# A change to a kernel

A Trainium2 kernel in raw Bass. Each change is traced through the code before it is run; then its result is given, and at the end why.

## The inputs

From the reference program:

~~~python
D_MODEL = 1024
BATCH = 1
SEQ = 256
DEPTH = 2
CTX_LEN = 256
GRID_W = 64
N_MIXERS = 3
NORM_EPS = 1e-6
F32 = jnp.float32
RW_HEAD = 64
RW_HEADS = D_MODEL // RW_HEAD
RW_DECAY_LORA = max(32, int(round(1.8 * D_MODEL ** 0.5 / 32)) * 32)
RW_AAA_LORA = max(32, int(round(1.8 * D_MODEL ** 0.5 / 32)) * 32)
RW_MV_LORA = max(32, int(round(1.3 * D_MODEL ** 0.5 / 32)) * 32)
RW_GATE_LORA = max(32, int(round(0.6 * D_MODEL ** 0.8 / 32)) * 32)
RW_LN_EPS = 64e-5
HY_ORDER = 2
HY_SHORT = 3
HY_EMB = 33
HY_BANDS = (HY_EMB - 1) // 2
HY_FILTER_HIDDEN = 64
HY_INNER_MLPS = 2
HY_FAST_DECAY = 0.3
HY_SLOW_DECAY = 1.5
HY_TARGET = 1e-2
MLA_HEADS = 16
MLA_NOPE = 64
MLA_ROPE = 32
MLA_V = 64
MLA_Q_LORA = 384
MLA_KV_LORA = 256
MLA_SCALE = (MLA_NOPE + MLA_ROPE) ** -0.5
MLA_Q_BLOCK = 128
ROPE_BASE = 10000.0
MOE_GROUPS = 4
MOE_PER_GROUP = 8
MOE_EXPERTS = MOE_GROUPS * MOE_PER_GROUP
MOE_TOPK = 2
MOE_HIDDEN = 512
MOE_ROWS = 256
~~~

The reference program's inputs, by name, type and shape:

~~~text
x: float32 [1, 256, 1024]
c: float32 [1, 1024]
ctx: float32 [1, 256, 1024]
c_ctx: float32 [1024]
ada_w: float32 [2, 1024, 6144]
ada_b: float32 [2, 6144]
norm_g: float32 [2, 2, 1024]
final_g: float32 [1024]
rw_mix: float32 [1, 6, 1024]
rw_wrkv: float32 [1, 3, 1024, 1024]
rw_wo: float32 [1, 1024, 1024]
rw_w0: float32 [1, 2, 1024]
rw_w1: float32 [1, 2, 1024, 64]
rw_w2: float32 [1, 2, 64, 1024]
rw_a0: float32 [1, 2, 1024]
rw_a1: float32 [1, 2, 1024, 64]
rw_a2: float32 [1, 2, 64, 1024]
rw_g1: float32 [1, 1024, 160]
rw_g2: float32 [1, 160, 1024]
rw_kk: float32 [1, 1024]
rw_ka: float32 [1, 1024]
rw_rk: float32 [1, 16, 64]
rw_lnw: float32 [1, 1024]
rw_lnb: float32 [1, 1024]
rw_v0: float32 [0, 1024]
rw_v1: float32 [0, 1024, 32]
rw_v2: float32 [0, 32, 1024]
hy_w_in: float32 [1, 1024, 3072]
hy_b_in: float32 [1, 3072]
hy_conv_w: float32 [1, 3, 3072]
hy_conv_b: float32 [1, 3072]
hy_f_w1: float32 [1, 33, 64]
hy_f_b1: float32 [1, 64]
hy_f_freq: float32 [1, 64]
hy_f_wi: float32 [1, 2, 64, 64]
hy_f_bi: float32 [1, 2, 64]
hy_f_w3: float32 [1, 64, 4096]
hy_skip: float32 [1, 2, 1024]
hy_w_out: float32 [1, 1024, 1024]
hy_b_out: float32 [1, 1024]
mla_w_down: float32 [0, 1024, 672]
mla_q_norm: float32 [0, 384]
mla_kv_norm: float32 [0, 256]
mla_w_uq: float32 [0, 384, 1536]
mla_w_ukv: float32 [0, 256, 2048]
mla_w_o: float32 [0, 1024, 1024]
moe_router: float32 [2, 1024, 36]
moe_router_b: float32 [2, 36]
moe_w_gate: float32 [2, 32, 1024, 512]
moe_w_up: float32 [2, 32, 1024, 512]
moe_w_down: float32 [2, 32, 512, 1024]
~~~

## The kernel

This version passes the check below. Parts that the changes do not touch are left out, as marked.

~~~python
import math
from contextlib import ExitStack
import numpy as np
import concourse.bass as bass
from concourse import mybir
F32 = mybir.dt.float32
I32 = mybir.dt.int32
U32 = mybir.dt.uint32
ALU = mybir.AluOpType
ACT = mybir.ActivationFunctionType
AX = mybir.AxisListType
P = 128
D = 1024
L = 256
KT = D // P
TT = L // P
NORM_EPS = 1e-6
EXPERTS, GROUPS, PER_GROUP, HIDDEN = 32, 4, 8, 512
CAP = 64
HK = HIDDEN // P
EXTRA = 8
PAIRS = EXPERTS // 2
def constants():
# ... lines 24 to 34 left out
    for n in range(7):
        b = 2 ** n
        same = (r // (2 * b) == c // (2 * b))
        parts[f"low{n}"] = same & (r % (2 * b) >= b) & (c % (2 * b) < b)
        parts[f"up{n}"] = parts[f"low{n}"].T
    parts["iota"] = np.broadcast_to(c, (P, P))
    at, cols = {}, 0
    for name, m in parts.items():
        at[name] = cols
        cols += P
    return at, np.concatenate([np.asarray(m, np.float32) for m in parts.values()], 1)
CONST_AT, CONST_ARRAY = constants()
N_CONST = CONST_ARRAY.shape[1]
class Shared:
    def __init__(self, nc, ctx, arena_cols):
        self.nc, self.ctx = nc, ctx
        self.const = ctx.enter_context(nc.sbuf_tensor("const", [P, N_CONST], F32))
        self.x_res = ctx.enter_context(nc.sbuf_tensor("x_res", [P, TT, D], F32))[:, :, :]
        self.cond = ctx.enter_context(nc.sbuf_tensor("cond", [P, KT], F32))[:, :]
        self.arena = ctx.enter_context(nc.sbuf_tensor("arena", [P, arena_cols], F32))
        self.banks = ctx.enter_context(nc.psum_tensor("banks", [P, 8, 512], F32))
        self.psum = [self.banks[:, b] for b in range(8)]
        self.cols = arena_cols
        self.at = 0
        self.sems = []
    def c(self, name, width=P, rows=P):
        return self.const[0:rows, CONST_AT[name]:CONST_AT[name] + width]
    def sem(self, name):
        self.sems.append(self.nc.alloc_semaphore(name=name))
        return self.sems[-1]
# ... lines 65 to 68 left out
    def take(self, *shape):
        n = int(np.prod(shape))
        assert self.at + n <= self.cols, (self.at, n, self.cols)
        v = self.arena[:, self.at:self.at + n]
        self.at += n
        names = " ".join(f"a{i}" for i in range(len(shape)))
        if len(shape) > 1:
# ... lines 76 to 135 stand in the diff
    OPS = PIECES * KT
    def __init__(self, s, ins, mods):
        self.s, self.ins, self.mods = s, ins, mods
        self.acc = [s.take(512), s.take(384), s.take(384)]
        self.ring = [s.take(512) for _ in range(self.RING)]
        self.bias, self.row = s.take(512), s.take(512)
        self.w_in = [s.sem(f"later_w_in{k}") for k in range(self.RING)]
        self.bias_in, self.used, self.row_out = (s.sem(n) for n in ("later_b_in", "later_used", "later_out"))
# ... lines 144 to 146 left out
    def columns(self, m, piece):
        if piece == 0:
            return 0, m.at(512, FIRST)
# ... lines 150 to 153 left out
    def load(self, sp, m):
        ada = self.ins["ada_w"].rearrange("l (p t) n -> l p t n", t=KT)
        for k in range(self.OPS):
            piece, t = divmod(k, KT)
            layer, cols = self.place(m, piece)
            if not (m.first and k < self.RING):
                sp.wait_ge(self.used, m.at(self.OPS, k - self.RING + 1))
            if t == 0:
                sp.dma_start(self.bias[0:1, 0:self.width(piece)], self.ins["ada_b"][layer, cols].unsqueeze(0)).then_inc(self.bias_in, 16)
            sp.dma_start(self.ring[k % self.RING][:, 0:self.width(piece)], ada[layer, :, t, cols]).then_inc(self.w_in[k % self.RING], 16)
    def accumulate(self, dve, m, k, wait_summed):
# ... lines 165 to 168 left out
        if t == 0:
            dve.wait_ge(self.bias_in, m.at(16 * self.PIECES, 16 * (piece + 1)))
            if not m.first:
                wait_summed(piece)
        dve.wait_ge(self.w_in[k % self.RING], m.at(16 * (self.OPS // self.RING), 16 * (k // self.RING + 1)))
        add = self.bias[:, 0:self.width(piece)] if t == 0 else acc
        dve.scalar_tensor_tensor(acc, w, self.s.cond[:, t:t + 1], add, ALU.mult, ALU.add).then_inc(self.used, 1)
    def total(self, pe, m, piece, bank):
        pe.wait_ge(self.used, m.at(self.OPS, KT * (piece + 1)))
        return pe.matmul(bank[0:1, 0:self.width(piece)], self.s.c("ones")[:, 0:1], self.acc[piece][:, 0:self.width(piece)], start=True, stop=True)
RW_LORA = 64
RW_GATE = 160
HEAD = 64
RW_LN_EPS = 64e-5
TOK = 2 * L
CH = D // P
HALF_DECAY = math.exp(-0.5)
class RwkvTensors:
    def __init__(self, s):
        s.at = 0
        self.xk, self.xv = s.take(KT, TOK), s.take(KT, TOK)
        self.xr = s.take(KT, L)
        self.wl, self.al = s.take(TOK), s.take(TOK)
        self.gl = s.take(2, L)
        self.oT = s.take(CH, L)
        self.chv = s.take(9, CH)
        self.after = s.at
def rwkv_inputs(s, r, ins, mods):
    nc = s.nc
    s.at = r.after
    hT = s.take(KT * 2, L + 2)
    xx = s.take(KT * 2, L)
    xw, xa = s.take(KT, TOK), s.take(KT, TOK)
    xg = s.take(KT, L)
    w1, a1 = s.take(KT, 2, RW_LORA), s.take(KT, 2, RW_LORA)
    g1 = s.take(KT, RW_GATE)
    ctxn = xw.rearrange("p (i a) b -> p i (a b)", i=4)[:, 0:TT]
    xn = xa.rearrange("p (i a) b -> p i (a b)", i=4)[:, 0:TT]
    xx_n = xx.rearrange("p (i a) b -> p i (a b)", i=4)[:, 2:4]
    junk = xx.rearrange("p a b -> p (a b)")[:, 0:D]
    rows = xg.rearrange("p a b -> p (a b)")[:, 0:P]
# ... lines 210 to 244 stand in the diff
                act.drain()
# ... lines 246 to 254 stand in the diff
            act.wait_ge(lora_done, 1)
            act.activation(r.wl, s.psum[0][:, :], ACT.Tanh)
            act.wait_ge(lora_done, 2)
            act.activation(r.al, s.psum[1][:, :], ACT.Copy)
            act.wait_ge(lora_done, 3)
            act.activation(r.gl[:, 0], s.psum[2][:, 0:L], ACT.Sigmoid)
            act.activation(r.gl[0:RW_GATE - P, 1], s.psum[2][0:RW_GATE - P, L:2 * L], ACT.Sigmoid)
        @block.tensor
        def _(pe):
            pe.wait_ge(rows_in, 9 * 16)
# ... lines 265 to 271 stand in the diff
                mm.then_inc(xnT_done, 1)
            pe.wait_ge(w_in, 5 * 16)
            pe.wait_ge(hT_ready, 2 * KT)
            for n, (w, x, bank) in enumerate(((w1, xw, 0), (a1, xa, 1))):
                pe.wait_ge(mixed, n + 1)
                for t in range(KT):
                    mm = pe.matmul(s.psum[bank][:, :], w[:, t].rearrange("p a b -> p (a b)"), x[:, t], start=(t == 0), stop=(t == KT - 1))
                mm.then_inc(lora_done, 1)
            pe.wait_ge(mixed, 3)
            for t in range(KT):
                pe.matmul(s.psum[2][:, 0:L], g1[:, t, 0:P], xg[:, t], start=(t == 0), stop=(t == KT - 1))
            for t in range(KT):
                mm = pe.matmul(s.psum[2][0:RW_GATE - P, L:2 * L], g1[:, t, P:RW_GATE], xg[:, t], start=(t == 0), stop=(t == KT - 1))
            mm.then_inc(lora_done, 1)
        @block.vector
# ... lines 287 to 298 stand in the diff
            dve.reciprocal(stat, stat)
            dve.drain()
# ... lines 301 to 322 stand in the diff
INV = 2 * (LEVELS - 1)
USES = ("v_tok", "b_tok0", "k_tok0", "b_tok1", "k_tok1", "w0", "w1", "a0", "a1", "rows", "k", "norm", "later0", "rg", "v",
        "later1", "later2", "spare")
FIRST_USES = ("w0", "w1", "a0", "a1", "k", "norm", "rg", "v")
class BlockIndex:
    def __init__(self, q, scale, offset):
        self.q, self.scale, self.offset = q, scale, offset
# ... lines 330 to 338 left out
    def first(self):
        return self.q is None and self.offset == 0
    @property
    def last(self):
        return self.q is None and self.offset == CH - 1
# ... lines 344 to 354 left out
def over_blocks(eng, before, body, after):
    before(BlockIndex(None, 0, -1))
    body(BlockIndex(None, 0, 0))
    with eng.Fori(0, CH // 2 - 1) as q:
        body(BlockIndex(q, 2, 1))
        body(BlockIndex(q, 2, 2))
    body(BlockIndex(None, 0, CH - 1))
    after(BlockIndex(None, 0, CH))
def rwkv_heads(s, r, ins, mods):
    nc = s.nc
    s.at = r.after
# ... lines 366 to 373 left out
    A = [[s.take(TOK) for _ in range(2)] for _ in range(2)]
# ... lines 375 to 409 left out
    (w_in, open_done, open_read, cv_ready, sq_ready, dec_ready, ex_ready,
     kk_ready, kd_ready, bon_ready, feat_ready, prod_done, prod_read, lm_ready, x0_ready,
     xt0_done, xt0_ready, ln_ready, z_done, z_ready, x_done, x_ready, g_done, gs_ready,
     u_done, us_ready, hy_done, h_ready, yvar, yroot, yn_ready, o_done, pool_step) = (s.sem(n) for n in names)
    IB, CB = (2, 3), 7
# ... lines 415 to 423 left out
    with nc.Block(name="rwkv_heads", no_gpsimd_drain=True) as block:
        @block.sync
        def _(sp):
            col = [ins["rw_wrkv"][0, n].rearrange("(p t) c -> p t c", t=KT) for n in range(3)]
            low = [ins["rw_w2"][0].rearrange("z r c -> (z r) c"), ins["rw_a2"][0].rearrange("z r c -> (z r) c"),
                   ins["rw_g2"][0, 0:P], ins["rw_g2"][0, P:RW_GATE]]
            def load(at):
                for n in range(3):
                    sp.dma_start(wkv[n], col[n][:, :, at]).then_inc(w_in, 16)
                sp.dma_start(w2, low[0][:, at]).then_inc(w_in, 16)
                sp.dma_start(a2, low[1][:, at]).then_inc(w_in, 16)
                sp.dma_start(g2[:, 0], low[2][:, at]).then_inc(w_in, 16)
                sp.dma_start(g2[0:RW_GATE - P, 1], low[3][:, at]).then_inc(w_in, 16)
# ... lines 437 to 445 left out
        def _(pool):
            def level_parts(m, j):
                for n in range(1, LEVELS):
                    if n >= 5 and not (m.first and j == 0):
                        before = after_level(m, j - 1, n, 1) if j else after_level(m.plus(-1), STEPS - 1, n, 1)
                        pool.wait_ge(z_done, before)
                        pool.sem_inc(pool_step, 1)
                    for z in range(2):
                        if n == 1:
                            pool.wait_ge(lm_ready, m.at(8, j * 2 + z + 1))
                            pool.sem_inc(pool_step, 1)
                        pool.tensor_tensor(Ln[z][n], Lm[z], two(s.c(("low", "up")[z] + str(n))), ALU.mult)
                        pool.drain()
                        pool.sem_inc(ln_ready, 1)
            def keys(m):
                nx = m.plus(1)
                pool.wait_ge(open_read, m.use_plus("k", 1))
                pool.sem_inc(pool_step, 1)
# ... lines 464 to 469 left out
                pool.sem_inc(kd_ready, 1)
                pool.wait_ge(open_read, m.use_plus("rg", 1))
                pool.sem_inc(pool_step, 1)
                to = bon[nx.parity]
# ... lines 474 to 479 left out
                pool.sem_inc(bon_ready, 1)
# ... lines 481 to 493 left out
        def _(pe):
# ... lines 495 to 498 left out
            def low_rank(m, name):
                nx = m.plus(1)
                if name == "w0":
                    pe.wait_ge(w_in, nx.at(112, 112))
                z = int(name[1])
                w, x = (w2, r.wl) if name[0] == "w" else (a2, r.al)
                rows = slice(z * RW_LORA, (z + 1) * RW_LORA)
                pe.matmul(open_bank(m, name)[:, :], w[rows, :], x[rows, :], start=True, stop=True).then_inc(open_done, 1)
# ... lines 507 to 514 left out
            def gate(m):
                bank = s.psum[m.open_bank("rg")]
                pe.matmul(bank[:, L:TOK], g2[:, 0], r.gl[:, 0], start=True, stop=False)
                rows = slice(0, RW_GATE - P)
                pe.matmul(bank[:, L:TOK], g2[rows, 1], r.gl[rows, 1], start=False, stop=True).then_inc(open_done, 1)
# ... lines 520 to 524 left out
            def turn(m, n):
# ... lines 526 to 529 left out
                bank = open_bank(m, name)
# ... lines 531 to 533 left out
            def rows(m):
                bank = open_bank(m, "rows")
# ... lines 536 to 541 left out
            def products(m, j, z):
                par = m.parity
                c = cols(j, z)
                if j == 0:
                    pe.wait_ge(feat_ready, m.at(2, z + 1))
                if not (m.first and j == 0 and z == 0):
                    pe.wait_ge(prod_read, m.at(8, j * 2 + z))
                left = [A[par][z], K[z], K[z], B[z]]
                right = [B[z], A[par][z], R[par][z], R[par][z]]
                for n in range(4 if j >= 2 else 2):
                    cr = c if n < 2 else slice(c.start - L, c.stop - L)
                    for h in range(2):
                        rows = slice(h * HEAD, (h + 1) * HEAD)
                        mm = pe.matmul(s.psum[h][:, n * P:(n + 1) * P], left[n][rows, c], right[n][rows, cr], start=True, stop=True)
                        done = [mm] if h == 0 else done + [mm]
                for mm in done:
                    mm.then_inc(prod_done, 1)
# ... lines 559 to 633 left out
            def body(m):
                def skip():
                    pe.sem_inc(open_done, 1)
                def slot(j, n):
# ... lines 638 to 659 left out
                    if m.last:
                        if (j, n) == (0, 6):
                            pe.sem_inc(open_done, 4)
                        if (j, n) == (1, 6):
                            pe.sem_inc(open_done, 2)
# ... lines 665 to 691 left out
            def after(m):
# ... lines 693 to 695 left out
                pe.wait_ge(yn_ready, CH)
                pe.wait_ge(open_read, last_use - 1)
                bank = s.psum[4]
# ... lines 699 to 704 left out
        def _(act):
# ... lines 706 to 708 left out
            def low_rank(m, name):
# ... lines 710 to 714 left out
                bank = read(m, name)
                z = int(name[1])
                dst, col = (sg[z], z) if name[0] == "w" else (av[z], 2 + z)
                act.activation(dst, bank[:, :], ACT.Sigmoid, bias=cv[:, col:col + 1]).then_inc(open_read, 1)
            def keys(m):
                bank = read(m, "k")
                act.activation(sqn, bank[:, :], ACT.Square, scale=cv[:, 4:5]).then_inc(sq_ready, 1)
                act.activation(kT, bank[:, :], ACT.Copy).then_inc(open_read, 1)
            def total(m, piece, uses=1):
                n = later.width(piece)
                if not (m.first and piece == 0):
                    act.wait_ge(later.row_out, m.at(16 * later.PIECES, 16 * piece))
                act.activation(later.row[0:1, 0:n], read(m, f"later{piece}", uses)[0:1, 0:n], ACT.Copy).then_inc(open_read, uses)
                act.wait_ge(open_read, m.use_plus(f"later{piece}", uses))
                layer, cols = later.place(m, piece)
                act.dma_start(mods[layer, 0, cols].unsqueeze(0), later.row[0:1, 0:n]).then_inc(later.row_out, 16)
            def norm(m):
                act.activation(sqn, read(m, "norm")[:, :], ACT.Sqrt).then_inc(open_read, 1)
            def receptance(m):
                bank = read(m, "rg")
# ... lines 735 to 737 left out
                act.activation(rT, bank[:, 0:L], ACT.Copy).then_inc(open_read, 1)
# ... lines 739 to 750 left out
            def turn(m, n):
                dst = (Vtok[m.parity], Btok[0], Ktok[0], Btok[1], Ktok[1])[n]
                act.activation(flat(dst), read(m, USES[n])[:, :], ACT.Copy).then_inc(open_read, 1)
# ... lines 754 to 768 left out
            def body(m):
                def skip():
                    act.wait_ge(open_done, m.use_plus("rows", 1))
                    act.sem_inc(open_read, 1)
                def slot(j, n):
# ... lines 774 to 784 left out
                    if (j, n) == (1, 2):
                        if m.first:
                            skip()
                        else:
                            act.activation(outT, read(m, "rows")[:, :], ACT.Copy).then_inc(open_read, 1)
# ... lines 790 to 793 left out
                    if m.last:
                        if (j, n) == (0, 6):
                            act.sem_inc(open_read, 4)
# ... lines 797 to 839 left out
        def _(dve):
# ... lines 841 to 920 left out
            def state(m, j):
                dve.wait_ge(hy_done, m.at(4, j + 1))
                if j >= 2:
                    for z in range(2):
                        y, dst = s.psum[CB][:, 256 + z * P:256 + (z + 1) * P], yt[:, CHUNK[z][j] - 2]
# ... lines 926 to 1051 left out
    s.at = r.after
# ... lines 1053 to 1056 left out
    with nc.Block(name="rwkv_output", no_gpsimd_drain=True) as block:
        @block.sync
        def _(sp):
            sp.dma_start(gate, mods[0, 0, 2 * D:3 * D].partition_broadcast(P)).then_inc(g_in, 16)
            sp.dma_start(s.x_res, ins["x"].rearrange("b (i p) d -> p (b i) d", p=P)).then_inc(g_in, 16)
            src = ins["rw_wo"][0].rearrange("(m p) n -> p m n", p=P)
            for h in range(2):
                sp.dma_start(wo[:, 4 * h:4 * h + 4], src[:, 4 * h:4 * h + 4]).then_inc(wo_in[h], 16)
        @block.tensor
        def _(pe):
            for m in range(CH):
                if m % 4 == 0:
                    pe.wait_ge(wo_in[m // 4], 16)
                for i in range(TT):
                    for h in range(2):
                        mm = pe.matmul(s.psum[i * 2 + h][:, :], r.oT[:, m, i * P:(i + 1) * P], wo[:, m, h * 512:(h + 1) * 512],
                                       start=(m == 0), stop=(m == CH - 1))
                        if m == CH - 1:
                            mm.then_inc(o_done, 1)
        @block.vector
        def _(dve):
            dve.wait_ge(g_in, 32)
            tmp = r.xk.rearrange("p a b -> p (a b)")
            for i in range(TT):
                for h in range(2):
                    k = i * 2 + h
                    c = slice(h * 512, (h + 1) * 512)
                    dve.wait_ge(o_done, k + 1)
                    dve.tensor_tensor(tmp[:, k * 512:(k + 1) * 512], s.psum[k][:, :], gate[:, c], ALU.mult)
                    dve.drain()
                    dve.tensor_tensor(s.x_res[:, i, c], s.x_res[:, i, c], tmp[:, k * 512:(k + 1) * 512], ALU.add)
def expert_layer(s, layer, ins, mods):
    nc = s.nc
    s.at = 0
# ... lines 1091 to 1099 left out
    hT = s.take(HK, P)
# ... lines 1101 to 1119 left out
    order = s.take(3 * EXPERTS)
# ... lines 1121 to 1136 left out
    rows_in, router_in, gate_in = s.sem(q + "rows_in"), s.sem(q + "router_in"), s.sem(q + "gate_in")
# ... lines 1138 to 1143 left out
    gate_done, up_done, down_done = s.sem(q + "gate"), s.sem(q + "up"), s.sem(q + "down")
    silu_ready, h_ready, hT_done, hT_ready = s.sem(q + "silu"), s.sem(q + "h"), s.sem(q + "hTd"), s.sem(q + "hT")
    y_ready, scat_done, acc_done = s.sem(q + "y"), s.sem(q + "scat"), s.sem(q + "acc")
    all_added = s.sem(q + "all_added")
# ... lines 1148 to 1154 left out
    with nc.Block(name=f"experts{layer}", no_gpsimd_drain=True) as block:
        @block.sync
        def _(sp):
            sp.dma_start(scale_b, mod_row(0, 4)).then_inc(rows_in, 16)
            sp.dma_start(shift_b, mod_row(0, 3)).then_inc(rows_in, 16)
            sp.dma_start(acc[:, 0, :], ins["norm_g"][layer, 1].partition_broadcast(P)).then_inc(rows_in, 16)
            sp.dma_start(router, ins["moe_router"][layer].rearrange("(p t) n -> p t n", t=KT)).then_inc(router_in, 16)
            sp.dma_start(router_b, ins["moe_router_b"][layer].partition_broadcast(P)).then_inc(router_in, 16)
            def load(dst, src, e, sem):
                sp.dma_start(flat(dst), src[layer, e]).then_inc(sem, 16)
# ... lines 1165 to 1239 left out
        def down_product(pe, i):
            pe.wait_ge(hT_ready, i + 1)
# ... lines 1242 to 1317 left out
        def copy_hidden(act, i):
            act.wait_ge(hT_done, i + 1)
            act.activation(flat(selwT), U[:, 0:TT * P], ACT.Copy)
            act.activation(flat(hT), G[:, :], ACT.Copy).then_inc(hT_ready, 1)
# ... lines 1322 to 1326 left out
        def _(act):
# ... lines 1328 to 1330 left out
            act.sem_inc(squares_done, 1)
# ... lines 1332 to 1339 left out
            act.sem_inc(exps_done, 1)
# ... lines 1341 to 1381 left out
        def _(dve):
            dve.wait_ge(rows_in, 48)
# ... lines 1384 to 1437 left out
            dve.sem_inc(shifted, 1)
# ... lines 1439 to 1471 left out
            dve.sem_inc(acc_done, 2)
# ... lines 1473 to 1531 left out
            dve.sem_inc(all_added, 1)
# ... lines 1533 to 1537 left out
        def _(pool):
            pool.wait_ge(gate_in, 16)
            pool.wait_ge(all_added, 1)
            pool.tensor_tensor(acc[:, 1], acc[:, 1], gate_b, ALU.mult)
            pool.drain()
            pool.tensor_tensor(s.x_res[:, 1], s.x_res[:, 1], acc[:, 1], ALU.add)
            pool.drain()
EMB, BANDS, FH = 33, 16, 64
# ... lines 1546 to 1564 left out
HY_CONST, HY_DELTAS = hyena_constants()
def hyena_layer(s, ins, mods):
    nc = s.nc
    s.at = 0
# ... lines 1569 to 1572 left out
    hc = s.take(HY_CONST.shape[1])
# ... lines 1574 to 1577 left out
    inv = [hc[:, o + (2 + n) * 512:o + (3 + n) * 512].rearrange("p (i f) -> p i f", i=2) for n in range(2)]
# ... lines 1579 to 1584 left out
    hT = s.take(KT, L)
# ... lines 1586 to 1589 left out
    w1, wi = s.take(FH), s.take(2, FH)
# ... lines 1591 to 1593 left out
    chv = s.take(P)
    skip = s.take(16)
    norm = s.take(16)
    sc, sh, ng = s.take(KT), s.take(KT), s.take(KT)
    stat = s.take(2)
    pos = s.take(L)
    rows, rows2 = up[0][:, 0:P], up[1][:, 0:P]
    gate, b_out = tmp[:, 0], tmp[:, 1]
    w_out = s.arena[:, 0:CH * D].rearrange("p (m n) -> p m n", m=CH)
    half_a, half_b = (f_w3[:, k * D:(k + 1) * D].rearrange("p (f n) -> p f n", f=2) for k in range(2))
    S = lambda n: s.sem("hy_" + n)
    hc_in, w_in, f3_in, win_in = S("hc_in"), S("w_in"), S("f3_in"), S("window_in")
    ring_in = [S(f"ring_in{k}") for k in range(SLOTS)]
    arg_done, hd_ready, f_done, win_ready = S("arg"), S("hd"), S("f"), S("win")
# ... lines 1608 to 1610 left out
    vec_in, rows_in, chv_done = S("vec_in"), S("rows_in"), S("chv_done")
    sq_done, var_done, root_done, xn_ready, xnT_done, hT_ready, scale_ready = (S(n) for n in
        ("sq", "var", "root", "xn", "xnT", "hT", "scale"))
    in_done, up_ready, u_ready = S("in_done"), S("up_ready"), S("u_ready")
    wout_in, row_in = [S(f"wout_in{h}") for h in range(2)], S("row_in")
    TAPS = (3, 4, 5, 6)
# ... lines 1617 to 1629 stand in the diff
            vecs = [ins["hy_b_in"][0], ins["hy_conv_b"][0]] + [ins["hy_conv_w"][0, k] for k in range(3)]
            for n, v in enumerate(vecs):
                sp.dma_start(rows[n * BLK:(n + 1) * BLK, :], v.rearrange("(m p) -> m p", p=P)).then_inc(rows_in, 16)
            sp.dma_start(rows2[0:16, :], ins["hy_skip"][0].rearrange("o (m p) -> (o m) p", p=P)).then_inc(rows_in, 16)
            for i in range(TT):
                sp.dma_start(window[:, i], ins["hy_deltas"].partition_broadcast(P)).then_inc(win_in, 16)
# ... lines 1636 to 1641 left out
        def _(pe):
            def layer1():
                pe.wait_ge(hc_in, 16)
                pe.wait_ge(w_in, 96)
                pe.matmul(s.psum[2][0:FH, 0:L], w1[0:EMB, :], zT[0:EMB, :], start=True, stop=True).then_inc(f_done, 1)
# ... lines 1647 to 1672 left out
            def magnitudes():
                pe.wait_ge(abs_ready, 1)
                for od in range(2):
                    for m in range(CH):
                        for i in range(TT):
                            mm = pe.matmul(s.psum[7][:, od * CH + m:od * CH + m + 1], hsum[:, od, i, m * P:(m + 1) * P],
                                           s.c("ones")[:, 0:1], start=(i == 0), stop=(i == TT - 1))
                mm.then_inc(abs_done, 1)
            def in_block(l, k, q):
                if q == 0:
                    pe.wait_ge(ring_in[k], l * 16 + 16)
                n = l * AHEAD + (4 * k + q)
                pe.wait_ge(up_ready, n + 1)
                for t in range(KT):
# ... lines 1687 to 1702 stand in the diff
                in_block(0, n // 4, n % 4)
                if n < 2:
                    inner_layer(n)
                else:
# ... lines 1707 to 1717 left out
        def _(act):
            def sine(n):
                act.wait_ge(arg_done, n + 1)
                act.activation(hd[0:FH, :], arg[0:FH, :], ACT.Sin).then_inc(hd_ready, 1)
            def biased(n, q):
                act.wait_ge(in_done, n + 1)
                act.wait_ge(u_ready, n + 1)
                bias = chv[:, n:n + 1] if isinstance(n, int) else chv[:, bass.ds(n, 1)]
                act.activation(up[q][:, 1:L + 1], s.psum[q][:, 0:L], ACT.Identity, bias=bias).then_inc(up_ready, 1)
            for i in range(TT):
                act.activation(tmp[:, 0], s.x_res[:, i], ACT.Square, accum_out=stat[:, i:i + 1])
                act.drain()
# ... lines 1730 to 1741 stand in the diff
            sine(2)
            act.wait_ge(win_in, 32)
            for i in range(TT):
                act.activation(window[:, i], window[:, i], ACT.Exp, scale=minus_t[:, i:i + 1]).then_inc(win_ready, 1)
# ... lines 1746 to 1758 left out
        def _(dve):
            def argument(n):
                dve.wait_ge(f_done, n + 1)
                x, k = arg[0:FH, :], turns[0:FH, :]
                dve.tensor_scalar(x, s.psum[2][0:FH, 0:L], fv[0:FH, n + 1:n + 2], fv[0:FH, 0:1], ALU.add, ALU.mult)
                dve.drain()
                dve.tensor_scalar(k, x, 1.0 / TWO_PI, ROUND, ALU.mult, ALU.add)
                dve.drain()
                dve.tensor_scalar(k, k, -ROUND, None, ALU.add)
                dve.drain()
                dve.scalar_tensor_tensor(x, k, -TWO_PI_HI, x, ALU.mult, ALU.add)
                dve.drain()
                dve.scalar_tensor_tensor(x, k, -TWO_PI_LO, x, ALU.mult, ALU.add)
                dve.drain()
                dve.tensor_scalar(x, x, math.pi, -math.pi, ALU.min, ALU.max).then_inc(arg_done, 1)
            def convolve(n, q):
                dve.wait_ge(up_ready, n + 3)
                if isinstance(n, int):
                    at = lambda k: chv[:, n + k * BLK:n + k * BLK + 1]
                    dst = u[:, n]
                else:
                    at = lambda k: chv[:, bass.ds(n + k * BLK, 1)]
                    dst = u[:, bass.ds(n, 1)].rearrange("p o c -> p (o c)")
# ... lines 1782 to 1785 left out
                dve.scalar_tensor_tensor(dst, up[q][:, 2:L + 2], at(4), pos, ALU.mult, ALU.add)
                dve.drain()
                dve.sem_inc(u_ready, 1)
            def windowed(n):
# ... lines 1790 to 1802 left out
                dve.sem_inc(taps_ready, 1)
            dve.wait_ge(sq_done, 1)
            dve.tensor_scalar(stat, stat, 1.0 / D, NORM_EPS, ALU.mult, ALU.add).then_inc(var_done, 1)
            dve.wait_ge(root_done, 1)
            dve.reciprocal(stat, stat)
# ... lines 1808 to 1814 stand in the diff
            dve.tensor_tensor(sc, sc, ng, ALU.mult).then_inc(scale_ready, 1)
            dve.wait_ge(chv_done, 1)
            dve.tensor_copy(chv[:, 0:5 * BLK], s.psum[7][:, 0:5 * BLK])
            dve.tensor_copy(skip, s.psum[7][:, 128:144])
            for k in range(2):
                dve.memset(up[k][:, 0:1], 0.0)
# ... lines 1821 to 1826 stand in the diff
                    argument(n + 1)
                else:
                    windowed(n - 2)
# ... lines 1830 to 1835 left out
            dve.sem_inc(abs_ready, 1)
# ... lines 1837 to 1846 left out
    with nc.Block(name="hyena_convolutions", no_gpsimd_drain=True) as block:
        @block.sync
        def _(sp):
            src = ins["hy_w_out"][0].rearrange("(m p) n -> p m n", p=P)
            for h in range(2):
                sp.dma_start(w_out[:, 4 * h:4 * h + 4], src[:, 4 * h:4 * h + 4]).then_inc(wout_in[h], 16)
            sp.dma_start(gate, mods[1, 0, 2 * D:3 * D].partition_broadcast(P)).then_inc(row_in, 16)
            sp.dma_start(b_out, ins["hy_b_out"][0].partition_broadcast(P)).then_inc(row_in, 16)
# ... lines 1855 to 1897 left out
        def _(act):
            for od in range(2):
                for half in range(2):
                    c = slice(half * 512, (half + 1) * 512)
                    for i in range(TT):
                        act.wait_ge(vT_done, od * 4 + half * 2 + i + 1)
                        act.activation(vt[:, i, c], s.psum[half * 2 + i][:, :], ACT.Copy).then_inc(vt_ready, 1)
                    for n in range(4):
                        part, ft = n // 2, n % 2
                        act.wait_ge(dft_done, (od * 2 + half) * 4 + n + 1)
                        act.activation(vhat[:, part, ft, c], s.psum[4 + n][:, :], ACT.Copy).then_inc(vhat_ready, 1)
        @block.gpsimd
        def _(pool):
            for od in range(2):
                for half in range(2):
                    c = slice(half * 512, (half + 1) * 512)
                    pool.wait_ge(vhat_ready, (od * 2 + half) * 4 + 4)
                    pool.tensor_tensor(prod[:, 1, :, c], vhat[:, 0, :, c], khat[:, od, 1, :, c], ALU.mult)
                    pool.tensor_tensor(half_b, vhat[:, 1, :, c], khat[:, od, 0, :, c], ALU.mult)
                    pool.drain()
                    pool.tensor_tensor(prod[:, 1, :, c], prod[:, 1, :, c], half_b, ALU.add).then_inc(imag_ready, 1)
                    pool.drain()
        @block.vector
        def _(dve):
            for od in range(2):
# ... lines 1923 to 1930 left out
                for m in range(CH):
# ... lines 1932 to 1936 left out
                    dve.tensor_tensor(u[:, m], u[:, m], u[:, (1 + od) * CH + m], ALU.mult).then_inc(y_ready, 1)
# ... lines 1938 to 1950 left out
def final_norm(s, ins, out):
    nc = s.nc
    s.at = 0
# ... lines 1954 to 1957 left out
    g_in, sq_done, var_done, root_done, y_ready, y_out = (s.sem("fin_" + n) for n in ("g", "sq", "var", "root", "y", "out"))
    with nc.Block(name="final_norm", no_gpsimd_drain=True) as block:
        @block.sync
        def _(sp):
            sp.dma_start(g, ins["final_g"].partition_broadcast(P)).then_inc(g_in, 16)
            dst = out[0].rearrange("(i p) d -> i p d", p=P)
            for i in range(TT):
                sp.wait_ge(y_ready, i + 1)
                sp.dma_start(dst[i], y[:, i]).then_inc(y_out, 16)
            sp.wait_ge(y_out, 16 * TT)
        @block.scalar
        def _(act):
            for i in range(TT):
                act.activation(junk, s.x_res[:, i], ACT.Square, accum_out=stat[:, i:i + 1])
                act.drain()
            act.sem_inc(sq_done, 1)
            act.wait_ge(var_done, 1)
            act.activation(stat, stat, ACT.Sqrt).then_inc(root_done, 1)
        @block.vector
        def _(dve):
            dve.wait_ge(sq_done, 1)
            dve.tensor_scalar(stat, stat, 1.0 / D, NORM_EPS, ALU.mult, ALU.add).then_inc(var_done, 1)
            dve.wait_ge(root_done, 1)
            dve.reciprocal(stat, stat)
            dve.wait_ge(g_in, 16)
            dve.drain()
            for i in range(TT):
                dve.scalar_tensor_tensor(y[:, i], s.x_res[:, i], stat[:, i:i + 1], g, ALU.mult, ALU.mult).then_inc(y_ready, 1)
def load_constants(s, ins):
    nc = s.nc
    const_in = s.sem("const_in")
    with nc.Block(name="constants", no_gpsimd_drain=True) as block:
        @block.sync
        def _(sp):
            sp.dma_start(s.const[:, :], ins["const"]).then_inc(const_in, 16)
            sp.wait_ge(const_in, 16)
USED = ["x", "c", "ctx", "c_ctx", "ada_w", "ada_b", "norm_g", "final_g",
        "rw_mix", "rw_wrkv", "rw_wo", "rw_w0", "rw_w1", "rw_w2", "rw_a0", "rw_a1", "rw_a2", "rw_g1", "rw_g2",
        "rw_kk", "rw_ka", "rw_rk", "rw_lnw", "rw_lnb",
        "hy_w_in", "hy_b_in", "hy_conv_w", "hy_conv_b", "hy_f_w1", "hy_f_b1", "hy_f_freq", "hy_f_wi", "hy_f_bi",
        "hy_f_w3", "hy_skip", "hy_w_out", "hy_b_out",
        "moe_router", "moe_router_b", "moe_w_gate", "moe_w_up", "moe_w_down"]
ARENA = 48000
def build(nc, ins, out):
    mods = nc.dram_tensor("mods", (2, 2, 6 * D), F32, kind="Internal").ap()
# ... lines 2003 to 2009 stand in the diff
        rwkv_output(s, r, ins, mods)
        s.clear_semaphores()
        expert_layer(s, 0, ins, mods)
        hyena_layer(s, ins, mods)
        expert_layer(s, 1, ins, mods)
# ... lines 2015 to 2021 left out
    ins = {n[3:]: nc.dram_tensor(n, a.shape, F32, kind="ExternalInput").ap() for n, a in arrays.items()}
# ... lines 2023 to 2026 left out
~~~

## The check

Each version is built for the chip and then run in the instruction-level simulator with its race detector on. The run must end, and the outputs must be finite and agree with the reference within bounds. A version can fail by a data race, a semaphore race, a deadlock, NaN or inf, wrong values, a read of memory that it has not written, or a refusal by the build. The simulator fills memory that was never written with NaN and refuses most reads of bytes that still belong to an earlier tile. The race detector takes semaphore waits and drains, with what follows from them, as order. Queue order serves between TensorE's matmuls and transposes, except in the row-tile case below; on another engine it does not order a compute instruction's write after an earlier compute instruction's read, whatever the distance. It also counts as data races, when nothing orders them, two engines on one PSUM bank and 32-partition quadrant, reads included; two matmuls from different row tiles of one tiling mode into one bank and quadrant; and two Pool instructions in which different Q7 cores both read or both write the same 16 partitions, the cores being counted from each operand's start partition. A wait on an engine's compute instruction covers its earlier compute instructions. Most reads of SBUF or PSUM bytes last written under another tensor's name are refused, padding included.

## Change 1, to the kernel above

~~~diff
--- before.py
+++ after.py
@@ -76,60 +76,57 @@
             v = v.rearrange(f"p ({names}) -> p {names}", **{f"a{i}": s for i, s in enumerate(shape)})
         return v
 FIRST = 2 * D
-def modulation(s, ins, mods):
-    nc = s.nc
-    s.at = 0
+class FirstModulation:
     PARTS = FIRST // 512
-    raw = s.take(2, KT)
-    sig = s.take(2, KT)
-    cond = s.take(KT, 32)
-    w = [s.take(FIRST) for _ in range(KT)]
-    bias, row = s.take(512), s.take(512)
-    cond_in, sig_done, cond_ready = s.sem("cond_in"), s.sem("cond_sig"), s.sem("cond_ready")
-    ada_in = [s.sem(f"ada_in{t}") for t in range(KT)]
-    bias_in, sum_done, row_ready, row_out = s.sem("ada_b_in"), s.sem("ada_sum"), s.sem("ada_row"), s.sem("ada_row_out")
-    ada = ins["ada_w"].rearrange("l (p t) n -> l p t n", t=KT)
-    with nc.Block(name="modulation", no_gpsimd_drain=True) as block:
-        @block.sync
-        def _(sp):
-            sp.dma_start(raw[:, 0], ins["c"].rearrange("b (p t) -> p (b t)", t=KT)).then_inc(cond_in, 16)
-            sp.dma_start(raw[:, 1], ins["c_ctx"].rearrange("(p t) -> p t", t=KT)).then_inc(cond_in, 16)
-            for t in range(KT):
-                sp.dma_start(w[t], ada[0, :, t, 0:FIRST]).then_inc(ada_in[t], 16)
-            for q in range(PARTS):
-                sp.dma_start(bias[q * 32:(q + 1) * 32, :],
-                             ins["ada_b"][0, q * 512:(q + 1) * 512].partition_broadcast(32)).then_inc(bias_in, 16)
-        @block.scalar
-        def _(act):
-            act.wait_ge(cond_in, 32)
-            act.activation(sig, raw, ACT.Sigmoid).then_inc(sig_done, 1)
-            act.wait_ge(row_ready, 1)
-            for q in range(PARTS):
-                for i in range(2):
-                    act.dma_start(mods[0, i, q * 512:(q + 1) * 512].unsqueeze(0),
-                                  row[q * 32 + i:q * 32 + i + 1, :]).then_inc(row_out, 16)
-            act.wait_ge(row_out, PARTS * 2 * 16)
-        @block.tensor
-        def _(pe):
-            pe.wait_ge(cond_ready, 1)
-            for t in range(KT):
-                pe.wait_ge(ada_in[t], 16)
-                for q in range(PARTS):
-                    mm = pe.matmul(s.psum[0][q * 32:(q + 1) * 32, :], cond[:, t],
-                                   w[t][:, q * 512:(q + 1) * 512], start=(t == 0), stop=(t == KT - 1),
-                                   tile_position=(0, q * 32))
-                    if t == KT - 1:
-                        mm.then_inc(sum_done, 1)
-        @block.vector
-        def _(dve):
-            dve.memset(cond, 0.0)
-            dve.drain()
-            dve.wait_ge(sig_done, 1)
-            dve.tensor_tensor(s.cond, raw[:, 0], sig[:, 0], ALU.mult)
-            dve.tensor_tensor(cond[:, :, 0:2].rearrange("p t i -> p i t"), raw, sig, ALU.mult).then_inc(cond_ready, 1)
-            dve.wait_ge(sum_done, PARTS)
-            dve.wait_ge(bias_in, PARTS * 16)
-            dve.tensor_tensor(row, s.psum[0][:, :], bias, ALU.add).then_inc(row_ready, 1)
+    def __init__(self, s, ins, mods, low):
+        self.s, self.ins, self.mods = s, ins, mods
+        self.raw, self.sig, self.cond = s.take(2, KT), s.take(2, KT), s.take(KT, 32)
+        self.w = [low[:, t * FIRST:(t + 1) * FIRST] for t in range(6)] + [s.take(FIRST) for _ in range(KT - 6)]
+        self.bias, self.row = s.take(512), s.take(512)
+        self.cond_in, self.sig_done, self.cond_ready = s.sem("cond_in"), s.sem("cond_sig"), s.sem("cond_ready")
+        self.ada_in = [s.sem(f"ada_in{t}") for t in range(KT)]
+        self.bias_in, self.sum_done, self.row_ready, self.row_out = (s.sem(n) for n in ("ada_b_in", "ada_sum", "ada_row", "ada_row_out"))
+    def load_conditions(self, sp):
+        sp.dma_start(self.raw[:, 0], self.ins["c"].rearrange("b (p t) -> p (b t)", t=KT)).then_inc(self.cond_in, 16)
+        sp.dma_start(self.raw[:, 1], self.ins["c_ctx"].rearrange("(p t) -> p t", t=KT)).then_inc(self.cond_in, 16)
+    def load_weights(self, sp):
+        ada = self.ins["ada_w"].rearrange("l (p t) n -> l p t n", t=KT)
+        for q in range(self.PARTS):
+            sp.dma_start(self.bias[q * 32:(q + 1) * 32, :],
+                         self.ins["ada_b"][0, q * 512:(q + 1) * 512].partition_broadcast(32)).then_inc(self.bias_in, 16)
+        for t in range(KT):
+            sp.dma_start(self.w[t], ada[0, :, t, 0:FIRST]).then_inc(self.ada_in[t], 16)
+    def sigmoid(self, act):
+        act.wait_ge(self.cond_in, 32)
+        act.activation(self.sig, self.raw, ACT.Sigmoid).then_inc(self.sig_done, 1)
+    def store(self, act):
+        act.wait_ge(self.row_ready, 1)
+        for q in range(self.PARTS):
+            for i in range(2):
+                act.dma_start(self.mods[0, i, q * 512:(q + 1) * 512].unsqueeze(0),
+                              self.row[q * 32 + i:q * 32 + i + 1, :]).then_inc(self.row_out, 16)
+    def wait_stored(self, sp):
+        sp.wait_ge(self.row_out, self.PARTS * 2 * 16)
+    def products(self, pe, bank):
+        pe.wait_ge(self.cond_ready, 1)
+        for t in range(KT):
+            pe.wait_ge(self.ada_in[t], 16)
+            for q in range(self.PARTS):
+                mm = pe.matmul(bank[q * 32:(q + 1) * 32, :], self.cond[:, t],
+                               self.w[t][:, q * 512:(q + 1) * 512], start=(t == 0), stop=(t == KT - 1),
+                               tile_position=(0, q * 32))
+                if t == KT - 1:
+                    mm.then_inc(self.sum_done, 1)
+    def conditions(self, dve):
+        dve.memset(self.cond, 0.0)
+        dve.drain()
+        dve.wait_ge(self.sig_done, 1)
+        dve.tensor_tensor(self.s.cond, self.raw[:, 0], self.sig[:, 0], ALU.mult)
+        dve.tensor_tensor(self.cond[:, :, 0:2].rearrange("p t i -> p i t"), self.raw, self.sig, ALU.mult).then_inc(self.cond_ready, 1)
+    def add_bias(self, dve, bank):
+        dve.wait_ge(self.sum_done, self.PARTS)
+        dve.wait_ge(self.bias_in, self.PARTS * 16)
+        dve.tensor_tensor(self.row, bank[:, :], self.bias, ALU.add).then_inc(self.row_ready, 1)
 class LaterModulation:
     PIECES = 3
     RING = 4
@@ -210,35 +207,52 @@
     mix = s.take(6, KT)
     sc, sh, ng = s.take(2, KT), s.take(2, KT), s.take(KT)
     stat = s.take(4)
+    first = FirstModulation(s, ins, mods, s.arena[:, 0:6 * FIRST])
     tok_in, vec_in, rows_in, w_in = s.sem("tok_in"), s.sem("vec_in"), s.sem("chrow_in"), s.sem("lora_in")
     sq_done, var_done, root_done, xn_ready = s.sem("sq_done"), s.sem("var_done"), s.sem("root1"), s.sem("xn_ready")
     scale_ready, xnT_done, hT_ready = s.sem("scale_ready"), s.sem("xnT_done"), s.sem("hT_ready")
     chv_done, pad_done, mixed = s.sem("chv_done"), s.sem("pad_done"), s.sem("mixed")
     lora_done, lora_out = s.sem("lora_done"), s.sem("lora_out")
-    order = ("w", "a", "g", "k", "v", "r")
+    order = ("w", "a", "g", "k", "r")
+    turn_order = (1, 2, 3, 4, 5, 6, 7, 0)
     which = {"r": 0, "w": 1, "k": 2, "v": 3, "a": 4, "g": 5}
     dst = {"r": r.xr, "w": xw, "k": r.xk, "v": r.xv, "a": xa, "g": xg}
+    xx_ready = s.sem("xx_ready")
+    def mix_tokens(dve, name):
+        k = which[name]
+        for t in range(KT):
+            if name in "rg":
+                args = (dst[name][:, t], xx[:, t * 2 + 1], mix[:, k, t:t + 1], hT[:, t * 2 + 1, 1:L + 1])
+            else:
+                args = (dst[name][:, t].rearrange("p (i c) -> p i c", i=2), xx[:, t * 2:t * 2 + 2],
+                        mix[:, k, t:t + 1], hT[:, t * 2:t * 2 + 2, 1:L + 1])
+            op = dve.scalar_tensor_tensor(*args, ALU.mult, ALU.add)
+        return op
     tiles = [(ctxn, 0), (ctxn, 1), (s.x_res, 0), (s.x_res, 1)]
     with nc.Block(name="rwkv_inputs", no_gpsimd_drain=True) as block:
         @block.sync
         def _(sp):
+            first.load_conditions(sp)
             sp.dma_start(ctxn, ins["ctx"].rearrange("b (i p) d -> p (b i) d", p=P)).then_inc(tok_in, 16)
             sp.dma_start(s.x_res, ins["x"].rearrange("b (i p) d -> p (b i) d", p=P)).then_inc(tok_in, 16)
-            for i in range(2):
-                sp.dma_start(sc[:, i], mods[0, 1 - i, D:2 * D].rearrange("(p t) -> p t", t=KT)).then_inc(vec_in, 16)
-                sp.dma_start(sh[:, i], mods[0, 1 - i, 0:D].rearrange("(p t) -> p t", t=KT)).then_inc(vec_in, 16)
             sp.dma_start(ng, ins["norm_g"][0, 0].rearrange("(p t) -> p t", t=KT)).then_inc(vec_in, 16)
             sp.dma_start(mix, ins["rw_mix"][0].rearrange("n (p t) -> p n t", t=KT)).then_inc(vec_in, 16)
+            vecs = [ins["rw_w0"][0, 0], ins["rw_w0"][0, 1], ins["rw_a0"][0, 0], ins["rw_a0"][0, 1], ins["rw_kk"][0],
+                    ins["rw_ka"][0], ins["rw_lnw"][0], ins["rw_lnb"][0], ins["rw_rk"][0].rearrange("h k -> (h k)")]
+            for n, v in enumerate(vecs):
+                sp.dma_start(rows[n * CH:(n + 1) * CH, :], v.rearrange("(m p) -> m p", p=P)).then_inc(rows_in, 16)
+            first.load_weights(sp)
             for z in range(2):
                 sp.dma_start(w1[:, :, z], ins["rw_w1"][0, z].rearrange("(p t) r -> p t r", t=KT)).then_inc(w_in, 16)
                 sp.dma_start(a1[:, :, z], ins["rw_a1"][0, z].rearrange("(p t) r -> p t r", t=KT)).then_inc(w_in, 16)
             sp.dma_start(g1, ins["rw_g1"][0].rearrange("(p t) r -> p t r", t=KT)).then_inc(w_in, 16)
-            vecs = [ins["rw_w0"][0, 0], ins["rw_w0"][0, 1], ins["rw_a0"][0, 0], ins["rw_a0"][0, 1], ins["rw_kk"][0],
-                    ins["rw_ka"][0], ins["rw_lnw"][0], ins["rw_lnb"][0], ins["rw_rk"][0].rearrange("h k -> (h k)")]
-            for n, v in enumerate(vecs):
-                sp.dma_start(rows[n * CH:(n + 1) * CH, :], v.rearrange("(m p) -> m p", p=P)).then_inc(rows_in, 16)
+            first.wait_stored(sp)
+            for i in range(2):
+                sp.dma_start(sc[:, i], mods[0, 1 - i, D:2 * D].rearrange("(p t) -> p t", t=KT)).then_inc(vec_in, 16)
+                sp.dma_start(sh[:, i], mods[0, 1 - i, 0:D].rearrange("(p t) -> p t", t=KT)).then_inc(vec_in, 16)
         @block.scalar
         def _(act):
+            first.sigmoid(act)
             act.wait_ge(tok_in, 32)
             for n, (src, i) in enumerate(tiles):
                 act.activation(junk, src[:, i], ACT.Square, accum_out=stat[:, n:n + 1])
@@ -246,9 +260,10 @@
             act.sem_inc(sq_done, 1)
             act.wait_ge(var_done, 1)
             act.activation(stat, stat, ACT.Sqrt).then_inc(root_done, 1)
+            first.store(act)
             act.wait_ge(scale_ready, 1)
-            for t in range(KT):
-                act.wait_ge(xnT_done, t + 1)
+            for k, t in enumerate(turn_order):
+                act.wait_ge(xnT_done, k + 1)
                 for i in range(2):
                     act.activation(hT[:, t * 2 + i, 1:L + 1], s.psum[t][:, i * L:(i + 1) * L], ACT.Identity,
                                    bias=sh[:, i, t:t + 1], scale=sc[:, i, t:t + 1]).then_inc(hT_ready, 1)
@@ -265,7 +280,10 @@
             pe.transpose(s.psum[7][:, 0:9 * CH], rows[0:9 * CH, :], s.c("ident")[0:9 * CH, 0:9 * CH]).then_inc(chv_done, 1)
             pe.wait_ge(xn_ready, 4)
             pe.wait_ge(chv_done, 2)
-            for t in range(KT):
+            for t in turn_order:
+                if t == 0:
+                    first.products(pe, s.psum[0])
+                    pe.wait_ge(first.row_ready, 1)
                 for n in range(4):
                     src = xn[:, n, t::KT] if n < 2 else xx_n[:, n - 2, t::KT]
                     mm = pe.transpose(s.psum[t][:, n * P:(n + 1) * P], src, s.c("ident"))
@@ -287,12 +305,7 @@
         def _(dve):
             dve.memset(hT[:, :, 0:1], 0.0)
             dve.memset(hT[:, :, L + 1:L + 2], 0.0)
-            dve.wait_ge(chv_done, 1)
-            dve.tensor_copy(r.chv.rearrange("p a b -> p (a b)"), s.psum[7][:, 0:9 * CH]).then_inc(chv_done, 1)
-            dve.wait_ge(vec_in, 6 * 16)
-            dve.tensor_scalar(sc, sc, 1.0, None, ALU.add)
-            dve.drain()
-            dve.tensor_tensor(sc, sc, ng.unsqueeze(1).to_broadcast([P, 2, KT]), ALU.mult).then_inc(scale_ready, 1)
+            first.conditions(dve)
             dve.wait_ge(sq_done, 1)
             dve.tensor_scalar(stat, stat, 1.0 / D, NORM_EPS, ALU.mult, ALU.add).then_inc(var_done, 1)
             dve.wait_ge(root_done, 1)
@@ -301,22 +314,32 @@
             for n, (src, i) in enumerate(tiles):
                 out = xn[:, n] if n < 2 else xx_n[:, n - 2]
                 dve.tensor_scalar(out, src[:, i], stat[:, n:n + 1], None, ALU.mult).then_inc(xn_ready, 1)
+            dve.wait_ge(chv_done, 1)
+            dve.tensor_copy(r.chv.rearrange("p a b -> p (a b)"), s.psum[7][:, 0:9 * CH]).then_inc(chv_done, 1)
+            first.add_bias(dve, s.psum[0])
+            dve.wait_ge(vec_in, 6 * 16)
+            dve.tensor_scalar(sc, sc, 1.0, None, ALU.add)
+            dve.drain()
+            dve.tensor_tensor(sc, sc, ng.unsqueeze(1).to_broadcast([P, 2, KT]), ALU.mult).then_inc(scale_ready, 1)
             dve.wait_ge(hT_ready, 2 * KT)
             dve.drain()
             dve.tensor_tensor(xx, hT[:, :, 0:L], hT[:, :, 2:L + 2], ALU.add)
             dve.drain()
             dve.scalar_tensor_tensor(xx, xx, 0.5, hT[:, :, 1:L + 1], ALU.mult, ALU.subtract)
             dve.drain()
+            dve.sem_inc(xx_ready, 1)
             for name in order:
-                k = which[name]
-                for t in range(KT):
-                    if name in "rg":
-                        args = (dst[name][:, t], xx[:, t * 2 + 1], mix[:, k, t:t + 1], hT[:, t * 2 + 1, 1:L + 1])
-                    else:
-                        args = (dst[name][:, t].rearrange("p (i c) -> p i c", i=2), xx[:, t * 2:t * 2 + 2],
-                                mix[:, k, t:t + 1], hT[:, t * 2:t * 2 + 2, 1:L + 1])
-                    op = dve.scalar_tensor_tensor(*args, ALU.mult, ALU.add)
-                op.then_inc(mixed, 1)
+                mix_tokens(dve, name).then_inc(mixed, 1)
+        @block.gpsimd
+        def _(pool):
+            pool.wait_ge(xx_ready, 1)
+            to = lambda t: r.xv[:, t].rearrange("p (i c) -> p i c", i=2)
+            for t in range(KT):
+                pool.tensor_scalar(to(t), xx[:, t * 2:t * 2 + 2], mix[:, which["v"], t:t + 1], None, ALU.mult)
+            pool.drain()
+            for t in range(KT):
+                pool.tensor_tensor(to(t), to(t), hT[:, t * 2:t * 2 + 2, 1:L + 1], ALU.add)
+            pool.drain()
 STEPS = TOK // P
 CHUNK = [[0, 1, 2, 3], [1, 0, 3, 2]]
 LEVELS = 7
@@ -1617,13 +1640,13 @@
     with nc.Block(name="hyena_inputs", no_gpsimd_drain=True) as block:
         @block.sync
         def _(sp):
-            sp.dma_start(w1[0:EMB, :], ins["hy_f_w1"][0]).then_inc(w_in, 16)
-            sp.dma_start(hc, ins["hy_const"]).then_inc(hc_in, 16)
             for n, v in enumerate((ins["hy_f_freq"][0], ins["hy_f_b1"][0], ins["hy_f_bi"][0, 0], ins["hy_f_bi"][0, 1])):
                 sp.dma_start(fv[0:FH, n:n + 1], v.unsqueeze(1)).then_inc(w_in, 16)
             sp.dma_start(sc, mods[1, 0, D:2 * D].rearrange("(p t) -> p t", t=KT)).then_inc(vec_in, 16)
             sp.dma_start(sh, mods[1, 0, 0:D].rearrange("(p t) -> p t", t=KT)).then_inc(vec_in, 16)
             sp.dma_start(ng, ins["norm_g"][1, 0].rearrange("(p t) -> p t", t=KT)).then_inc(vec_in, 16)
+            sp.dma_start(w1[0:EMB, :], ins["hy_f_w1"][0]).then_inc(w_in, 16)
+            sp.dma_start(hc, ins["hy_const"]).then_inc(hc_in, 16)
             src = ins["hy_w_in"][0].rearrange("(p t) n -> p t n", t=KT)
             sp.dma_start(win_ring[0], src[:, :, 0:512]).then_inc(ring_in[0], 16)
             sp.dma_start(wi[0:FH], ins["hy_f_wi"][0].rearrange("n i o -> i n o")).then_inc(w_in, 16)
@@ -1687,16 +1710,14 @@
                     mm = pe.matmul(s.psum[q % 2][:, 0:L], win_ring[k][:, t, q * P:(q + 1) * P], hT[:, t],
                                    start=(t == 0), stop=(t == KT - 1))
                 mm.then_inc(in_done, 1)
-            layer1()
             pe.wait_ge(xn_ready, TT)
             for t in range(KT):
-                if t == 2:
-                    pe.wait_ge(arg_done, 1)
                 for i in range(TT):
                     mm = pe.transpose(s.psum[t][:, i * P:(i + 1) * P], vt[:, i, t::KT], s.c("ident"))
                 mm.then_inc(xnT_done, 1)
+            pe.wait_ge(hT_ready, KT)
+            layer1()
             pe.wait_ge(rows_in, 96)
-            pe.wait_ge(hT_ready, KT)
             pe.transpose(s.psum[7][:, 0:5 * BLK], rows[0:5 * BLK, :], s.c("ident")[0:5 * BLK, 0:5 * BLK])
             pe.transpose(s.psum[7][:, 128:144], rows2[0:16, :], s.c("ident")[0:16, 0:16]).then_inc(chv_done, 1)
             for n in range(AHEAD):
@@ -1730,12 +1751,12 @@
             act.sem_inc(sq_done, 1)
             act.wait_ge(var_done, 1)
             act.activation(stat, stat, ACT.Sqrt).then_inc(root_done, 1)
-            sine(0)
             act.wait_ge(scale_ready, 1)
             for t in range(KT):
                 act.wait_ge(xnT_done, t + 1)
                 act.activation(hT[:, t], s.psum[t][:, 0:L], ACT.Identity, bias=sh[:, t:t + 1], scale=sc[:, t:t + 1]).then_inc(hT_ready, 1)
             act.sem_inc(up_ready, 2)
+            sine(0)
             biased(0, 0)
             sine(1)
             biased(1, 1)
@@ -1808,7 +1829,6 @@
             dve.drain()
             for i in range(TT):
                 dve.tensor_scalar(vt[:, i], s.x_res[:, i], stat[:, i:i + 1], None, ALU.mult).then_inc(xn_ready, 1)
-            argument(0)
             dve.wait_ge(vec_in, 48)
             dve.tensor_scalar(sc, sc, 1.0, None, ALU.add)
             dve.drain()
@@ -1821,6 +1841,7 @@
                 dve.memset(up[k][:, L + 1:L + 2], 0.0)
             dve.drain()
             dve.sem_inc(u_ready, 2)
+            argument(0)
             for n in range(AHEAD):
                 convolve(n, n % 2)
                 if n < 2:
@@ -2003,7 +2024,6 @@
     with ExitStack() as ctx:
         s = Shared(nc, ctx, ARENA)
         load_constants(s, ins)
-        modulation(s, ins, mods)
         r = RwkvTensors(s)
         rwkv_inputs(s, r, ins, mods)
         rwkv_heads(s, r, ins, mods)
~~~

### Trace

1. The diff, hunk by hunk.
- `modulation` becomes class `FirstModulation`. It has the same semaphores; six of its eight `w[t]` tiles lie in `low`, and its PSUM bank is a parameter.
- `rwkv_inputs` setup: `first` over `s.arena[:, 0:6 * FIRST]`, `order` without "v", `turn_order`, `xx_ready` and `mix_tokens`.
- Sync queue: conditions first, weights later, and the `mods` reads after `wait_stored`.
- ACT: `first.sigmoid`, `first.store`, and hT in `turn_order`.
- PE: `first.products` into bank 0 before turn 0.
- DVE: `conditions` early, chv copy moved, `add_bias`, `xx_ready`.
- A new Pool body computes `r.xv`.
- Hyena: DMAs are reordered, and `layer1`, `sine(0)` and `argument(0)` move later (bank 2).
- `build` drops the call to `modulation`.

2. Space. `RwkvTensors`: xk 0–4096, xv to 8192, xr to 10240, wl and al to 11264, gl to 11776, oT to 13824, chv to 13896. Then hT takes 4128 (18024), xx 4096 (22120), xw and xa 8192 (30312), xg 2048 (32360), w1 and a1 2048 (34408), g1 1280 (35688), mix 48, sc/sh/ng 40, stat 4 (35780). `first` adds 288, two weights of 2048, and 1024, ending at 41188 of 48000. It fits.

3. Does `low` (0–12288) collide with a live buffer? It covers xk, xv, xr, wl, al, gl and the first 512 columns of oT. chv starts at 13824, outside it. DVE writes xk and xr only after `add_bias`, which waits `sum_done` for 4, raised by the t=7 products. PE matmuls complete in program order, as the Trainium skill's TensorE page states, so all reads of w[0..7] are over. ACT writes wl, al and gl after `lora_done`, from later PE matmuls. Pool writes xv (w[2], w[3]) after `xx_ready`, which DVE raises later still. Each overwrite has a chain.

4. Is there a wait cycle in `rwkv_inputs`? Sync issues every input load before its only wait, `row_out` 128. ACT: `cond_in` 32, sigmoid, squares, `sq_done`, `var_done`, root, then `store` waits `row_ready`. DVE: `sig_done`, `sq_done`, `root_done`, four xn tiles, `chv_done` 1 raised to 2, then `sum_done` 4. PE: `rows_in` 144, chv transpose, `xn_ready` 4, `chv_done` 2, turns 1 to 7 with no ACT wait between, then products on `cond_ready` and `ada_in`, then `row_ready`. DVE needs nothing from turn 0 before raising `row_ready`. ACT's eight DMAs give 128, sync loads sc and sh, `vec_in` reaches 32 + 64 = 96, and `scale_ready` frees ACT. Turn 0 is the eighth `xnT_done`, matched by `k + 1` = 8. `hT_ready` reaches 16. No cycle.

5. PSUM. Turns 1–7 use banks 1–7. Bank 7 held the chv transpose, which DVE copies before `chv_done` 2, and PE waits for that. Bank 0 has no earlier user in this block. Products write quadrants q=0..3 from one row tile with column tiles, and the PSUM page permits different column tiles in one bank. `first_mm` clears only its own quadrant, so the four groups stay independent. DVE reads bank 0 after `sum_done` 4; PE writes it again after `row_ready`. ACT's first hT read waits `scale_ready`, later on DVE than the bank 0 read. The later lora matmuls in banks 0, 1 and 2 wait `hT_ready` 16. Closed by those waits.

6. DRAM `mods`. ACT's queue writes rows 0 and 1, columns 0–2047. The DMA page says neither queue nor engine orders a later read, so a wait is needed: `sp.wait_ge(self.row_out, self.PARTS * 2 * 16)` precedes the four reads, and 128 is the full count. `row` is produced before `row_ready`, which `store` awaits.

7. Aliases under the moved lines. `rows` is xg: PE reads it, `chv_done` follows, DVE writes xg only afterwards. ctxn is xw, read by DVE for xn; that read precedes `xn_ready`, then PE, `xnT_done`, ACT, `hT_ready` 16, DVE. The same chain covers xn in xa and xx_n in xx. `junk` is xx columns 0–1023, while xx_n starts at 2048. The hT edge memsets touch columns 0 and 257, ACT writes 1–256; a drain precedes the xx read. No gap remains.

8. Conditions. The memset of all 32 columns is drained before columns 0 and 1 are written, so columns 2–31 are zero, not NaN. `raw` reaches DVE through `sig_done`, after ACT's `cond_in`. `s.cond` is first read in a later block.

9. The Pool body. Are xx, mix and hT ready there? DVE waited `vec_in` 96 and `hT_ready` 16, drained xx, then `sem_inc(xx_ready, 1)`. Trip t=0 reads xx rows 0–1, t=3 rows 6–7, t=7 rows 14–15, each [P, 2, 256], matching `to(t)`. All operands are SBUF and start at partition 0, so each core keeps its own 16 partitions. A drain parts the products from the in-place adds, and a last drain ends the body. DVE meanwhile writes xw, xa, xg, xk and xr only. The value xx·mix[3] + hT is the old formula. The port sharing with DVE costs time only.

10. `mixed`: w, a, g give 1, 2, 3, and PE waits at most 3. Without "v" the total is 5; no printed wait asks for more.

11. Hyena. Bank 2: the transposes no longer follow `layer1`, so dropping `arg_done` at t=2 removes a guard with nothing left to guard. `layer1` now follows `hT_ready` 8, when ACT has read all banks. `w_in` still totals 96. DVE's `argument(0)` comes after `u_ready` 2; needing `chv_done`, it depends on PE transposes issued after `layer1`, which need no DVE result of that point.

12. The chain by count: ACT raises `up_ready` to 2, `sine(0)` gets `arg_done` 1, and `biased(0, 0)` gets `in_done` 1 from the n=0 block, which needs `up_ready` 1. `inner_layer(0)` follows the n=0 block; its lines are left out. DVE's `convolve(0)` needs `up_ready` 3 from `biased(0, 0)`, then `argument(1)` needs `f_done` 2. `sine(1)` and `biased(1, 1)` repeat this with `in_done` 2. `fv` and `hc` reach DVE through `f_done`. While DVE reads bank 2, PE writes banks 7, 0 and 1. The aliases of `arg` and `hd` are left out; the printed uses show no earlier access, only later ones.

13. Weighing: no fault follows from the printed lines. The riskiest new access is the reuse of `low` by xv on Pool, closed by `pool.wait_ge(xx_ready, 1)` behind `sum_done`. The forecast is a pass, with small doubt over hidden aliases.

Verdict before the run: it passes the check (chance of passing: 88 in 100).

### Result

The version passed the check.

## Why change 1 passed

A near version was refused by the build:

~~~text
ValueError: I-358: Engine Pool is invalid for TensorScalarPtr instruction. Must be DVE. A scalar_tensor_tensor runs only on the Vector engine (DVE), and the compiler refuses the program. Use nc.vector.scalar_tensor_tensor
  line 2023, in build: rwkv_inputs(s, r, ins, mods)
  line 333, in rwkv_inputs: @block.gpsimd
  line 336, in _: mix_tokens(pool, "v")
  line 229, in mix_tokens: op = eng.scalar_tensor_tensor(*args, ALU.mult, ALU.add)
~~~

From that version to this one:

~~~diff
--- before.py
+++ after.py
@@ -219,5 +219,5 @@
     dst = {"r": r.xr, "w": xw, "k": r.xk, "v": r.xv, "a": xa, "g": xg}
     xx_ready = s.sem("xx_ready")
-    def mix_tokens(eng, name):
+    def mix_tokens(dve, name):
         k = which[name]
         for t in range(KT):
@@ -227,5 +227,5 @@
                 args = (dst[name][:, t].rearrange("p (i c) -> p i c", i=2), xx[:, t * 2:t * 2 + 2],
                         mix[:, k, t:t + 1], hT[:, t * 2:t * 2 + 2, 1:L + 1])
-            op = eng.scalar_tensor_tensor(*args, ALU.mult, ALU.add)
+            op = dve.scalar_tensor_tensor(*args, ALU.mult, ALU.add)
         return op
     tiles = [(ctxn, 0), (ctxn, 1), (s.x_res, 0), (s.x_res, 1)]
@@ -334,5 +334,10 @@
         def _(pool):
             pool.wait_ge(xx_ready, 1)
-            mix_tokens(pool, "v")
+            to = lambda t: r.xv[:, t].rearrange("p (i c) -> p i c", i=2)
+            for t in range(KT):
+                pool.tensor_scalar(to(t), xx[:, t * 2:t * 2 + 2], mix[:, which["v"], t:t + 1], None, ALU.mult)
+            pool.drain()
+            for t in range(KT):
+                pool.tensor_tensor(to(t), to(t), hT[:, t * 2:t * 2 + 2, 1:L + 1], ALU.add)
             pool.drain()
 STEPS = TOK // P
~~~

The easiest place to break was the move of the "v" mix from the Vector engine to Pool. The old work was one fused operation per t, `scalar_tensor_tensor(*args, ALU.mult, ALU.add)`. The near version's helper issued it as `op = eng.scalar_tensor_tensor(...)`, and its Pool body called `mix_tokens(pool, "v")`. The build refused that with I-358: a `scalar_tensor_tensor` "runs only on the Vector engine (DVE)". That rule comes from the message.

The passing version keeps the helper on `dve`. On Pool it spells the sum in two operations that the build accepted: `pool.tensor_scalar(to(t), ..., None, ALU.mult)`, then `pool.tensor_tensor(to(t), to(t), hT[...], ALU.add)`. The split makes the add read what the multiply wrote, and the `pool.drain()` between the loops supplies that order.

The move also needs order across engines. `pool.wait_ge(xx_ready, 1)` follows `dve.sem_inc(xx_ready, 1)`, which DVE issues after its waits for `vec_in` 96 and `hT_ready` 16 and after draining `xx`. DVE has also passed `sum_done` 4 by then, so the first modulation's weights `w[2]` and `w[3]`, which lie in `xv`, have been read. The simulator pass does not settle the chip; a chip run is not run.

The trace in hindsight. The outcome was right, but its main risk was only partly closed. Step 9 decided the Pool body: order, partitions, drain and formula all recount correctly. It checked that operands are in SBUF, yet not which instructions Pool accepts, which is where the near version failed.

Step 12 is false in "While DVE reads bank 2, PE writes banks 7, 0 and 1". The printed transposes into bank 7 end before `chv_done`, which DVE awaits before `argument(0)`, and `magnitudes` waits `abs_ready`, raised after the arguments. That leaves banks 0 and 1 among the printed blocks.

Step 12 also rests on the left-out `inner_layer` and the aliases of `arg` and `hd`. The pass settles those doubts for the simulator.

To carry over. When an elementwise step moves from the Vector engine to Pool, check that Pool accepts each instruction, since `scalar_tensor_tensor` is refused there; where the step is split in two, check for a wait or an explicit drain between the write and the dependent read.
